# A change to a kernel

A Trainium2 kernel in Tile. Each change is traced through the code before it is run; then its result is given, and at the end why.

## The inputs

From the reference program:

~~~python
D_MODEL = 1024
BATCH = 1
SEQ = 256
DEPTH = 2
CTX_LEN = 256
GRID_W = 64
N_MIXERS = 4
Q_BLOCK = 128
ROPE_THETA = 10000.0
NORM_EPS = 1e-6
N_MOD = 9
D_FF = 2816
NEG_INF = -1e30
DA_QK_DIM = 64
DA_HEADS = D_MODEL // (2 * DA_QK_DIM)
DA_V_DIM = 2 * DA_QK_DIM
DA_QKV = 2 * DA_HEADS * 2 * DA_QK_DIM + DA_HEADS * DA_V_DIM
GA_HEAD_DIM = 128
GA_HEADS = D_MODEL // GA_HEAD_DIM
GA_KV_HEADS = 2
MLA_HEADS = 16
MLA_Q_RANK = 256
MLA_KV_RANK = 128
MLA_NOPE_DIM = 64
MLA_ROPE_DIM = 32
MLA_V_DIM = 64
SWA_HEAD_DIM = 64
SWA_HEADS = D_MODEL // SWA_HEAD_DIM
SWA_KV_HEADS = 2
WINDOW = 128
BAND = Q_BLOCK + 2 * WINDOW
ROPE_THETA_2 = 500000.0
ROPE_DIM = 16
DSA_HEADS = 8
DSA_HEAD_DIM = 64
DSA_NOPE_DIM = DSA_HEAD_DIM - ROPE_DIM
DSA_KV_RANK = 128
DSA_V_DIM = 64
IDX_HEADS = 4
IDX_DIM = 64
INDEX_TOPK = 256
SB_HEADS = 8
SB_HEAD_DIM = 64
ML_HEADS = 4
ML_HEAD_DIM = 128
ML_CHUNK = 64
ML_CONV = 4
N_BRANCHES = 3
BRANCH_WIDTH = 512
DSA_Q_WIDTH = DSA_HEADS * DSA_HEAD_DIM
def setup_inputs(seed=0):
    out = dict(first_inputs(seed))
    for name, value in second_inputs(seed + 1).items():
        if name != "x":
            out[name + "_2"] = value
    return out
def setup_inputs(seed=0):
    import zlib
    import numpy as np
    out = dict(_drawn_inputs(seed))
    spreads = {}
    factors = {'da_subln': 4.095,
     'ga_q_norm': 8.0,
     'ga_k_norm': 8.0,
     'dsa_kv_norm_w_2': 8.0,
     'ml_i_bias_2': 182.065,
     'ml_f_bias_2': 3.047,
     'ml_norm_w_2': 8.0,
     'norm_w_2': 4.714,
     'final_norm_w_2': 22.691}
    for name, (base, spread) in spreads.items():
        noise = np.random.default_rng([zlib.crc32(name.encode()), seed]).standard_normal(out[name].shape)
        drawn = base * np.exp(spread * noise) if base else spread * noise
        out[name] = __import__('jax').numpy.asarray(drawn.astype(out[name].dtype))
    for name, factor in factors.items():
        out[name] = (out[name] * factor).astype(out[name].dtype)
    return out
~~~

## The kernel

This version passes the check below. Parts that the changes do not touch are left out, as marked.

~~~python
import numpy as np
import concourse.bass as bass
from concourse import mybir
F32 = mybir.dt.float32
F32R = mybir.dt.float32r
AF = mybir.ActivationFunctionType
ALU = mybir.AluOpType
AX = mybir.AxisListType
PSUM = bass.MemoryType.PSUM
D = 1024
KC = 8
DFF = 2816
EPS = 1e-6
LAMBDA_INIT = 0.8 - 0.6
PSUM_TAGS = ({"p": 2, "s": 2, "a": 2, "o": 1, "f": 1}, {"p": 2, "s": 2, "a": 1, "b": 3})
PSUM_OF = {}
for _t, _n in (("p", "psq psk psv pstok psvec pscond"), ("s", "psS psst pslam"), ("ps", "psg psy psG"), ("o", "pso psR"),
               ("f", "psada"), ("of", "psQ psO"), ("a", "psrot psvt pspt psot psadt psqs")):
    PSUM_OF.update({(0, n): _t for n in _n.split()})
for _t, _n in (("p", "psp psckv"), ("s", "psL psI psR psst psol"), ("a", "psrot psvec psiw psct psuk psqa psdt psya psf"),
               ("b", "pstk psz psC psyb pscm psmS psn psyc psgt")):
    PSUM_OF.update({(1, n): _t for n in _n.split()})
SBUF_TAGS = ({"y": 9, "t": 3, "P": 4},
             {"d": 10, "e": 7, "m": 7, "t": 1, "th": 2, "E": 3, "br": 4, "mg": 3, "z": 2, "mix": 4})
SBUF_OF = {}
for _t, _n in (("y", "y q kk v"), ("t", "sg g adasb vT trot osq o ksq qsq lr lp vr crow csil"), ("P", "P0 P1 PT P adaw"),
               ("d", "kz iq kR sc csq ck dq qa olat dPT ya"), ("e", "sbq sbk sbv sbvt yb"), ("m", "mlu mlth mlv wt hn yc"),
               ("th", "th tho uk ukT"), ("E", "rl dE"), ("br", "bh bl"), ("mg", "mg"), ("z", "z"), ("mix", "acc")):
    SBUF_OF.update({n: _t for n in _n.split()})
PASSES = ((0, 6), (6, 14), (14, 22))
HALF = (slice(0, 256), slice(256, 512))
def rows_of(ap, p=128):
    return ap.rearrange("(k p) c -> p k c", p=p)
class Block:
    def __init__(self, tc, I, out, probe=None):
        self.tc, self.nc, self.I, self.out, self.probe = tc, tc.nc, I, out, probe
        self.turns, self.feeds = {}, []
    def load(self, src, nk, cols):
        raw = self.rawp.tile([128, 8, 256], F32, name="raw", tag="raw")
        self.nc.sync.dma_start(raw[:, 0:nk, 0:cols], src.rearrange("(k p) c -> p k c", p=128))
        return raw
    def unit(self, raw, nk, c0, cols=128):
        nc = self.nc
        wh = self.wp.tile([128, 8, cols], F32R, name="wh", tag=f"wh{cols}")
        wl = self.wp.tile([128, 8, cols], F32R, name="wl", tag=f"wl{cols}")
        r = raw[:, 0:nk, c0:c0 + cols]
        nc.scalar.copy(wh[:, 0:nk, :], r)
        nc.vector.tensor_sub(wl[:, 0:nk, :], r, wh[:, 0:nk, :].bitcast(F32))
        return wh, wl
    def mm3(self, ps, w, k, xh, xl, first, last):
        mm = self.nc.tensor.matmul
        wh, wl = w
        mm(ps, lhsT=wh[:, k, :], rhs=xh, start=first, stop=False)
        mm(ps, lhsT=wh[:, k, :], rhs=xl, start=False, stop=False)
        mm(ps, lhsT=wl[:, k, :], rhs=xh, start=False, stop=last)
    def split(self, hi, lo, src):
        self.nc.scalar.copy(hi, src)
        self.nc.vector.tensor_sub(lo, src, hi.bitcast(F32))
    def setup(self):
        nc, I, cp = self.nc, self.I, self.cp
        self.ident = cp.tile([128, 128], F32, name="ident")
        nc.sync.dma_start(self.ident, I['k_ident'])
        self.ones = cp.tile([128, 128], F32, name="ones")
        nc.vector.memset(self.ones, 1.0)
        self.perm2 = cp.tile([128, 128], F32, name="perm2")
        self.neghalf = cp.tile([128, 16], F32, name="neghalf")
        nc.vector.memset(self.neghalf, -0.5)
        crow = self.t2("crow")[0:16, 0:128]
        nc.scalar.dma_start(crow[0:8, :], I['c'].rearrange("o (k p) -> (o k) p", p=128))
        nc.scalar.dma_start(crow[8:16, :], I['c_ctx'].rearrange("(k p) -> k p", p=128))
        csil = self.t2("csil")[0:16, 0:128]
        nc.scalar.activation(csil, crow, AF.Silu)
        ps = self.pst("pscond")
        nc.tensor.transpose(ps[:, 0:16], csil, self.ident[0:16, 0:16])
        self.cst = cp.tile([128, 8, 32], F32, name="cst")
        nc.vector.memset(self.cst, 0.0)
        nc.vector.tensor_copy(self.cst[:, :, 0:2], ps[:, 0:16].rearrange("p (c k) -> p k c", c=2))
        self.adab = self.vecs([I['ada_b'][i].rearrange("(r p) -> r p", p=128) for i in range(2)], "adab")
        self.ng = self.vecs([I['norm_g'].rearrange("i j (r p) -> (i j r) p", p=128)], "ng")
        self.mT = [cp.tile([128, 72, 2], F32, name=f"mT{i}") for i in range(2)]
    def more_vecs(self, ws, name):
        v = self.vecs([a for _, a in ws], name)
        o = 0
        for n, a in ws:
            self.col[n] = v[:, o:o + a.shape[0]]
            o += a.shape[0]
    def vecs(self, aps, name):
        nc = self.nc
        n = sum(a.shape[0] for a in aps)
        dst = (self.small if self.phase else self.cp).tile([128, n], F32, name=name)
        o = 0
        todo = list(aps)
        while todo:
            rows = self.t2("vr")
            r = 0
            while todo and r + todo[0].shape[0] <= 128:
                a = todo.pop(0)
                nc.scalar.dma_start(rows[r:r + a.shape[0], 0:128], a)
                r += a.shape[0]
# ... lines 100 to 102 left out
            o += r
        return dst
    def adaln(self, i, grp, whole=False):
        nc = self.nc
        cols = min(2048, 9 * D - grp * 2048)
        nj = cols // 512
        st = {}
        def load(k):
            src = self.I['ada_w'][i, k * 128:(k + 1) * 128, grp * 2048:grp * 2048 + cols]
            if whole:
                rv = self.rawp.tile([128, 8, 256], F32, name="raw", tag="raw").rearrange("p a b -> p (a b)")
                nc.sync.dma_start(rv[:, 0:cols], src)
                st[k] = [rv[:, 512 * j:512 * (j + 1)] for j in range(nj)]
            else:
                st[k] = [self.t2("adaw") for j in range(nj)]
                for j in range(nj):
                    nc.sync.dma_start(st[k][j], src[:, 512 * j:512 * (j + 1)])
        def step(k):
            if k == 0:
                st['ps'] = self.pst("psada")
            for j in range(nj):
                nc.tensor.matmul(st['ps'][32 * j:32 * j + 32, :], lhsT=self.cst[:, k, :], rhs=st[k][j],
                                 start=k == 0, stop=k == 7, tile_position=(0, 32 * j))
        def finish():
            np_ = 32 * nj
            sb = self.t2("adasb")
            nc.vector.tensor_copy(sb[0:np_, :], st['ps'][0:np_, :])
            pt = self.pst("psadt")
            for q in range(4):
                nc.tensor.transpose(pt[:, q * 128:q * 128 + np_], sb[0:np_, q * 128:(q + 1) * 128], self.ident[0:np_, 0:np_])
            for q in range(4):
                src = pt[:, q * 128:q * 128 + np_].rearrange("p (j r) -> p j r", r=32)[:, :, 0:2]
                c0 = grp * 16 + q
                dst = self.mT[i][:, c0:c0 + 4 * nj - 3:4, :]
                b = self.adab[:, 72 * i + c0:72 * i + c0 + 4 * nj - 3:4].unsqueeze(2).to_broadcast([128, nj, 2])
                nc.vector.tensor_tensor(dst, src, b, ALU.add)
        return ([lambda: load(0)] + [lambda k=k: (step(k), load(k + 1)) for k in range(7)] + [lambda: (step(7), finish())])
    def gtab(self, i, kind, k):
        nc = self.nc
        t = self.gp.tile([128, 8, 2], F32, name="gt", tag="gt")
        if kind == 'pre':
            j, gi, add, mul = k + 1, {0: 0, 3: 2, 6: 4}[k], 1.0, 1.0
        else:
            j, gi, add, mul = k + 2, {0: 1, 3: 3, 6: 5}[k], 0.0, (1.0 if k == 3 else 0.5)
        g = self.ng[:, (i * 6 + gi) * 8:(i * 6 + gi) * 8 + 8].unsqueeze(2).to_broadcast([128, 8, 2])
        nc.vector.tensor_scalar(t, self.mT[i][:, j * 8:j * 8 + 8, :], add, mul, ALU.add, ALU.mult)
        nc.vector.tensor_tensor(t, t, g, ALU.mult)
        return t
    def rstd_rows(self, acc, n=256, mean=1.0 / D):
        nc = self.nc
        nt = n // 128
        ps = self.pst("psst")
        for t in range(nt):
            nc.tensor.matmul(ps[:, t:t + 1], lhsT=acc[:, t * 128:(t + 1) * 128], rhs=self.ones[:, 0:1])
        var = self.tp.tile([128, 4], F32, name="var", tag="var", bufs=4)
        nc.vector.tensor_scalar(var[:, 0:nt], ps[:, 0:nt], mean, EPS, ALU.mult, ALU.add)
        rs = self.tp.tile([128, 4], F32, name="rs", tag="rs", bufs=4)
        nc.gpsimd.tensor_tensor(rs[:, 0:nt], var[:, 0:nt], self.neghalf[:, 0:nt], ALU.pow)
        R = self.pst("psR")
        for t in range(nt):
            dg = self.tp.tile([128, 128], F32, name="dg", tag="dg", bufs=4)
            nc.vector.tensor_scalar(dg, self.ident, rs[:, t:t + 1], None, ALU.mult)
            nc.tensor.matmul(R[:, t * 128:(t + 1) * 128], lhsT=self.ones, rhs=dg)
        return R
    def sumsq(self, src_of, hf, tag):
        nc = self.nc
        acc = self.tp.tile([128, 256], F32, name="acc", tag=tag, bufs=2)
        for c in range(KC):
            if c == 0:
                nc.scalar.activation(acc, src_of(c), AF.Square)
            else:
                sq = self.tp.tile([128, 256], F32, name="sq", tag="sq", bufs=2)
                nc.scalar.activation(sq, src_of(c), AF.Square)
                nc.vector.tensor_add(acc, acc, sq)
        return acc
    def post_norm(self, hf, G):
        nc = self.nc
        s = HALF[hf]
        acc = self.sumsq(lambda c: self.y[c][:, s], hf, "acc")
        R = self.rstd_rows(acc)
        for c in range(KC):
            t = self.tp.tile([128, 256], F32, name="t", tag="t", bufs=4)
            nc.vector.scalar_tensor_tensor(t, self.y[c][:, s], G[:, c, hf:hf + 1], R[:, 0:256], ALU.mult, ALU.mult)
            (nc.vector if c % 2 else nc.gpsimd).tensor_tensor(self.h[hf][c], self.h[hf][c], t, ALU.add)
    def pre_norm(self, hf, G, mT, k):
        nc = self.nc
        s = HALF[hf]
        acc = self.sumsq(lambda c: self.h[hf][c], hf, "acc")
        R = self.rstd_rows(acc)
        for c in range(KC):
            t = self.tp.tile([128, 256], F32, name="t", tag="t", bufs=4)
            g = G[:, c, hf:hf + 1] if mT is not None else G[:, c:c + 1]
            nc.vector.scalar_tensor_tensor(t, self.h[hf][c], g, R[:, 0:256], ALU.mult, ALU.mult)
            if mT is None:
                nc.scalar.copy(self.xh[c][:, s], t)
                nc.vector.tensor_sub(self.xl[c][:, s], t, self.xh[c][:, s].bitcast(F32))
            else:
                B = mT[:, k * 8 + c, hf:hf + 1]
                nc.scalar.activation(self.xh[c][:, s], t, AF.Identity, bias=B)
                nc.vector.scalar_tensor_tensor(self.xl[c][:, s], t, B, self.xh[c][:, s].bitcast(F32), ALU.add, ALU.subtract)
    def new_x(self, n=512):
        self.xh = [self.xp.tile([128, n], F32R, name=f"xh{c}", tag=f"xh{c}") for c in range(KC)]
        self.xl = [self.xp.tile([128, n], F32R, name=f"xl{c}", tag=f"xl{c}") for c in range(KC)]
    def new_y(self):
        self.y = [self.t2("y") for c in range(KC)]
    def ffn(self, i, f, halves, done, fill=()):
        nc, I = self.nc, self.I
        w_in, w_out = I['ffn_w_in'][i, f], I['ffn_w_out'][i, f]
        n = 256 * len(halves)
        self.new_y()
        self.fill = list(fill)
        self.places = DFF // 128 + 4 * len(PASSES) - 2
        for pi, (p0, p1) in enumerate(PASSES):
            nk = p1 - p0
            gh, gl = {}, {}
            for c in range(p0, p1, 2):
                rg = self.load(w_in[:, c * 128:c * 128 + 256], 8, 256)
                ru = self.load(w_in[:, DFF + c * 128:DFF + c * 128 + 256], 8, 256)
                tiles = []
                order = []
                for j in range(2):
                    for raw in (rg, ru):
                        w = self.unit(raw, 8, j * 128)
                        ps = self.pst("psg")
                        tiles.append((w, ps))
                if c == 0:
                    for hf in halves:
                        s = HALF[hf]
                        for k in range(KC):
                            for w, ps in tiles:
                                self.mm3(ps[:, s], w, k, self.xh[k][:, s], self.xl[k][:, s], k == 0, k == 7)
                for j in range(2):
                    if c > 0:
                        for w, ps in tiles[2 * j:2 * j + 2]:
                            for k in range(KC):
                                self.mm3(ps[:, 0:n], w, k, self.xh[k][:, 0:n], self.xl[k][:, 0:n], k == 0, k == 7)
                    pg, pu = tiles[2 * j][1], tiles[2 * j + 1][1]
                    sg = self.t2("sg")
                    nc.scalar.activation(sg[:, 0:n], pg[:, 0:n], AF.Silu)
                    g = self.t2("g")
                    nc.vector.tensor_mul(g[:, 0:n], sg[:, 0:n], pu[:, 0:n])
                    a = self.sp.tile([128, 512], F32R, name="gh", tag="slot")
                    b = self.sp.tile([128, 512], F32R, name="gl", tag="slot")
                    nc.vector.tensor_copy(a[:, 0:n], g[:, 0:n])
                    nc.vector.tensor_sub(b[:, 0:n], g[:, 0:n], a[:, 0:n].bitcast(F32))
                    gh[c + j], gl[c + j] = a, b
                    self.place()
            last = pi == len(PASSES) - 1
            self.wout(w_out[p0 * 128:p1 * 128], [gh[k] for k in range(p0, p1)], [gl[k] for k in range(p0, p1)], halves,
                      pi == 0, done if last else None)
    def place(self):
        n = -(-len(self.fill) // max(self.places, 1))
        self.places -= 1
        for _ in range(n):
            self.fill.pop(0)()
    def wout(self, w, oh, ol, halves, first, done=None):
        nc, nk = self.nc, len(oh)
        n = 256 * len(halves)
        split = done is not None and len(halves) == 2
        for cp, cols in ((0, 2), (2, 2), (4, 4)) if split else ((0, 2), (2, 2), (4, 2), (6, 2)):
            us = []
            for c in range(cp, cp + cols, 2):
                raw = self.load(w[:, c * 128:c * 128 + 256], nk, 256)
                us += [self.unit(raw, nk, j * 128) for j in range(2)]
            for s in ([HALF[h] for h in halves] if cols == 4 else [slice(0, n)]):
                for j in range(cols):
                    ps = self.pst("psy")[:, 0:s.stop - s.start]
                    y = self.y[cp + j][:, s]
                    for k in range(nk):
                        self.mm3(ps, us[j], k, oh[k][:, s], ol[k][:, s], k == 0, k == nk - 1)
                    if first:
                        nc.scalar.copy(y, ps)
                    else:
                        nc.vector.tensor_add(y, y, ps)
                if cols == 4:
                    done(s.start // 256)
            if cols == 2:
                self.place()
        if done and not split:
            done(0)
    def proj(self, ps, w, xs, sls, nk=8):
        for s in sls:
            for k in range(nk):
                self.mm3(ps[:, s], w, k, xs[0][k][:, s], xs[1][k][:, s], k == 0, k == nk - 1)
    def t2(self, name, dt=F32):
        tag = SBUF_OF[name]
        return self.yp.tile([128, 512], dt, name=name, tag=tag, bufs=SBUF_TAGS[self.phase][tag])
    def pst(self, name):
        key = (self.phase, name)
        n = self.turns[key] = self.turns.get(key, -1) + 1
        tag = PSUM_OF[key][n % len(PSUM_OF[key])]
        return self.psA.tile([128, 512], F32, name=name, tag=tag, bufs=PSUM_TAGS[self.phase][tag])
    def tiny(self, name, n=8):
        return self.tp.tile([128, 16], F32, name=name, tag="tiny", bufs=32)[:, 0:n]
    def rope(self, x, n, perm, cs):
        nc = self.nc
        ps = self.pst("psrot")
        nc.tensor.matmul(ps[:, 0:n * 256], lhsT=perm, rhs=x)
        v = lambda a: a.rearrange("p (n t) -> p n t", t=256)
        cos = cs[:, 0:1, :].to_broadcast([128, n, 256])
        sin = cs[:, 1:2, :].to_broadcast([128, n, 256])
        tr = self.t2("trot")
        nc.vector.tensor_tensor(v(tr[:, 0:n * 256]), v(ps[:, 0:n * 256]), sin, ALU.mult)
        nc.gpsimd.tensor_tensor(v(x), v(x), cos, ALU.mult)
        nc.vector.tensor_add(x, x, tr[:, 0:n * 256])
    def load_cs(self, name):
        t = self.cp.tile([128, 2, 256], F32, name="cs", tag="cs")
        self.nc.sync.dma_start(t, self.I[name])
        return t
    def rsqrt(self, ss, n, mean, name):
        nc = self.nc
        var = self.tiny("var" + name, n)
        nc.vector.tensor_scalar(var, ss, mean, EPS, ALU.mult, ALU.add)
        rs = self.tiny("rs" + name, n)
        nc.gpsimd.tensor_tensor(rs, var, self.neghalf[:, 0:n], ALU.pow)
        return rs
    def da(self, done):
        nc, I = self.nc, self.I
        w = I['da_w_in'][0]
        self.perm2 = self.cp.tile([128, 128], F32, name="perm2")
        nc.scalar.dma_start(self.perm2, I["k_perm2"])
        self.col = {}
        self.more_vecs((('da_subln', I['da_subln']), ('ga_q_norm', I['ga_q_norm']), ('ga_k_norm', I['ga_k_norm'])), "misc1")
        cs = self.load_cs('k_cs_da')
        lr = self.t2("lr")[0:1, 0:256]
        nc.sync.dma_start(lr, I['da_lambda'].rearrange("o a b -> o (a b)"))
        l4 = lr.rearrange("o (a b) -> o a b", b=64)
        lp = self.t2("lp")[0:1, 0:128].rearrange("o (a b) -> o a b", b=64)
        nc.vector.tensor_mul(lp, l4[:, 0:4:2, :], l4[:, 1:4:2, :])
        ls = self.cp.tile([1, 4], F32, name="ls")
        nc.vector.tensor_reduce(ls[:, 0:2], lp, AX.X, ALU.add)
        nc.scalar.activation(ls[:, 0:2], ls[:, 0:2], AF.Exp)
        nc.vector.tensor_sub(ls[:, 2:3], ls[:, 1:2], ls[:, 0:1])
        nc.vector.tensor_scalar(ls[:, 2:3], ls[:, 2:3], -LAMBDA_INIT, None, ALU.add)
        pl = self.pst("pslam")
        nc.tensor.matmul(pl[:, 0:1], lhsT=self.ones[0:1, :], rhs=ls[:, 2:3])
        lam = self.cp.tile([128, 2], F32, name="lam")
        nc.vector.memset(lam[:, 0:1], 1.0)
        nc.vector.tensor_copy(lam[:, 1:2], pl[:, 0:1])
        sub = self.cp.tile([128, 1], F32, name="sub")
        nc.vector.tensor_scalar(sub, self.col['da_subln'], 1.0 - LAMBDA_INIT, None, ALU.mult)
        us = {}
        def front(h):
            if h % 2 == 0:
                raws = [self.load(w[:, g * 1024 + h * 128:g * 1024 + h * 128 + 256], 8, 256) for g in range(3)]
                for j in range(2):
                    us[h + j] = [self.unit(raw, 8, j * 128) for raw in raws]
            pqkv = [self.pst(n) for n in ("psq", "psk", "psv")]
            for s in (HALF if h == 0 else (slice(0, 512),)):
                for ps, u in zip(pqkv, us[h]):
                    self.proj(ps, u, (self.xh, self.xl), [s])
            q, kk = self.t2("q"), self.t2("kk")
            nc.scalar.mul(q, pqkv[0], 0.125)
            nc.scalar.copy(kk, pqkv[1])
            v = self.vtok(pqkv[2], self.t2("v"))
            self.rope(q[:, 0:256], 1, self.perm2, cs)
            self.rope(kk[:, 0:256], 1, self.perm2, cs)
            return q, kk, v
        oh, ol = [], []
        nxt = front(0)
        for h in range(8):
            cur = nxt
            if h < 7:
                nxt = front(h + 1)
            a, b = self.da_head(cur, lam, sub)
            oh.append(a)
            ol.append(b)
        self.new_y()
        self.wout(I['da_w_out'][0], oh, ol, (0, 1), True, done)
    def vtok(self, psv, v):
        nc = self.nc
        vT = self.t2("vT")
        nc.scalar.copy(vT, psv)
        pt = self.pst("psvt")
        for t in range(4):
            nc.tensor.transpose(pt[:, t * 128:(t + 1) * 128], vT[:, t * 128:(t + 1) * 128], self.ident)
        nc.vector.tensor_copy(v, pt)
        return v
    def da_head(self, qkv, lam, sub):
        nc = self.nc
        q, kk, v = qkv
        po = self.pst("pso")
        for qt in range(4):
            nk = 512 if qt < 2 else 256
            k0 = 512 - nk
            S = [self.pst("psS") for c in range(2)]
            nm = self.tiny("nm", 2)
            for c in range(2):
                r = slice(64 * c, 64 * c + 64)
                nc.tensor.matmul(S[c][:, 0:nk], lhsT=q[r, qt * 128:qt * 128 + 128], rhs=kk[r, k0:512])
            for c in range(2):
                nc.vector.tensor_reduce(nm[:, c:c + 1], S[c][:, 0:nk], AX.X, ALU.max, negate=True)
            sm = self.tiny("sm", 2)
            P = [self.t2("P0"), self.t2("P1")]
            for c in range(2):
                nc.scalar.activation(P[c][:, 0:nk], S[c][:, 0:nk], AF.Exp, bias=nm[:, c:c + 1], accum_out=sm[:, c:c + 1])
            rr = self.tiny("rr", 2)
            nc.vector.reciprocal(rr, sm)
            nc.vector.tensor_mul(rr, rr, lam)
            nc.vector.tensor_scalar(P[0][:, 0:nk], P[0][:, 0:nk], rr[:, 0:1], None, ALU.mult)
            nc.vector.scalar_tensor_tensor(P[0][:, 0:nk], P[1][:, 0:nk], rr[:, 1:2], P[0][:, 0:nk], ALU.mult, ALU.add)
            pt = self.pst("pspt")
            for kt in range(nk // 128):
                nc.tensor.transpose(pt[:, kt * 128:(kt + 1) * 128], P[0][:, kt * 128:(kt + 1) * 128], self.ident)
            PT = self.t2("PT")
            nc.scalar.copy(PT[:, 0:nk], pt[:, 0:nk])
            for kt in range(nk // 128):
                vk = k0 + kt * 128
                nc.tensor.matmul(po[:, qt * 128:qt * 128 + 128], lhsT=PT[:, kt * 128:(kt + 1) * 128],
                                 rhs=v[:, vk:vk + 128], start=kt == 0, stop=kt == nk // 128 - 1)
        o = self.t2("o")
        sq = self.t2("osq")
        ss = self.tiny("ss", 4)
        v4 = lambda a: a.rearrange("p (t d) -> p t d", d=128)
        nc.scalar.activation(sq, po, AF.Square)
        nc.vector.tensor_reduce(ss, v4(sq), AX.X, ALU.add)
        rs = self.rsqrt(ss, 4, 1.0 / 128, "o")
        nc.vector.tensor_tensor(v4(o), v4(po), rs.unsqueeze(2).to_broadcast([128, 4, 128]), ALU.mult)
        pt = self.pst("psot")
        for t in range(4):
            nc.tensor.transpose(pt[:, t * 128:(t + 1) * 128], o[:, t * 128:(t + 1) * 128], self.ident)
        a = self.sp.tile([128, 512], F32R, name="oh", tag="slot")
        b = self.sp.tile([128, 512], F32R, name="ol", tag="slot")
        nc.scalar.activation(a, pt, AF.Identity, scale=sub)
        nc.vector.scalar_tensor_tensor(b, pt, sub, a.bitcast(F32), ALU.mult, ALU.subtract)
        return a, b
    def ga(self, done):
        nc, I = self.nc, self.I
        w = I['ga_w_in'][0]
        cs = self.load_cs('k_cs_ga')
        gq, gk = self.col['ga_q_norm'], self.col['ga_k_norm']
        rk = self.load(w[:, 1024:1280], 8, 256)
        rv = self.load(w[:, 1280:1536], 8, 256)
        us = [[self.unit(raw, 8, j * 128) for raw in (rk, rv)] for j in range(2)]
        kvps = [[self.pst("psk"), self.pst("psv")] for j in range(2)]
        for hf in range(2):
            for j in range(2):
                for ps, u in zip(kvps[j], us[j]):
                    self.proj(ps, u, (self.xh, self.xl), [HALF[hf]])
        kv = []
        for j in range(2):
            psk, psv = kvps[j]
            k = self.sp.tile([128, 512], F32, name="gk", tag="slot")
            sq = self.t2("ksq")
            nc.scalar.activation(sq, psk, AF.Square)
            R = self.rstd_rows(sq, 512, 1.0 / 128)
            nc.scalar.activation(k, psk, AF.Identity, scale=gk)
            nc.vector.tensor_tensor(k, k, R[:, 0:512], ALU.mult)
            self.rope(k[:, 0:256], 1, self.perm2, cs)
            v = self.vtok(psv, self.sp.tile([128, 512], F32, name="gv", tag="slot"))
            kv.append((k, v))
        us = {}
        def front(h):
            if h % 2 == 0:
                raw = self.load(w[:, h * 128:h * 128 + 256], 8, 256)
                for j in range(2):
                    us[h + j] = self.unit(raw, 8, j * 128)
            psq = self.pst("psq")
            self.proj(psq, us[h], (self.xh, self.xl), [HALF[0]])
            q = self.t2("q")[:, 0:256]
            nc.scalar.activation(q, psq[:, 0:256], AF.Identity, scale=gq)
            sq = self.t2("qsq")
            nc.scalar.activation(sq[:, 0:256], psq[:, 0:256], AF.Square)
            pss = self.pst("psqs")
            for t in range(2):
                nc.tensor.matmul(pss[:, t:t + 1], lhsT=sq[:, t * 128:(t + 1) * 128], rhs=self.ones[:, 0:1])
            rq = self.rsqrt(pss[:, 0:2], 2, 1.0 / 128, "q")
            nc.vector.tensor_scalar(rq, rq, 128.0 ** -0.5, None, ALU.mult)
            self.rope(q, 1, self.perm2, cs)
            return q, rq
        def back(q, rq, k, v):
            nm, sm, rr = self.tiny("nm", 2), self.tiny("sm", 2), self.tiny("rr", 2)
            Ps = []
            S = [self.pst("psS") for t in range(2)]
            for t in range(2):
                nc.tensor.matmul(S[t], lhsT=q[:, t * 128:(t + 1) * 128], rhs=k)
                nc.vector.tensor_reduce(nm[:, t:t + 1], S[t], AX.X, ALU.max, negate=True)
            nc.vector.tensor_mul(nm, nm, rq)
            for t in range(2):
                P = self.t2("P")
                nc.scalar.activation(P, S[t], AF.Exp, bias=nm[:, t:t + 1], scale=rq[:, t:t + 1],
                                     accum_out=sm[:, t:t + 1])
                Ps.append(P)
            nc.vector.reciprocal(rr, sm)
            for t in range(2):
                nc.vector.tensor_scalar(Ps[t], Ps[t], rr[:, t:t + 1], None, ALU.mult)
            po = self.pst("pso")
            for kp in range(2):
                pt = self.pst("pspt")
                for kt in range(2):
                    for t in range(2):
                        nc.tensor.transpose(pt[:, kt * 256 + t * 128:kt * 256 + t * 128 + 128],
                                            Ps[t][:, (2 * kp + kt) * 128:(2 * kp + kt) * 128 + 128], self.ident)
                PT = self.t2("PT")
                nc.scalar.copy(PT, pt)
                for kt in range(2):
                    kk = 2 * kp + kt
                    nc.tensor.matmul(po[:, 0:256], lhsT=v[:, kk * 128:(kk + 1) * 128], rhs=PT[:, kt * 256:(kt + 1) * 256],
                                     start=kk == 0, stop=kk == 3)
            ab = self.sp.tile([128, 512], F32R, name="ohl", tag="slot")
# ... lines 503 to 506 left out
        nxt = front(0)
# ... lines 508 to 515 left out
        self.wout(I['ga_w_out'][0], oh, ol, (0,), True, done)
    def pair(self, raw, nk=8, x=None, c0=0):
        xh, xl = x or (self.xh, self.xl)
        ps = self.pst("psp")
        us = [self.unit(raw, nk, c0 + j * 128) for j in range(2)]
        for j in range(2):
            for k in range(nk):
                self.mm3(ps[:, j * 256:(j + 1) * 256], us[j], k, xh[k], xl[k], k == 0, k == nk - 1)
        return ps
    def silu_gate(self, ps, name):
        nc = self.nc
        th = self.t2("th")
        nc.scalar.activation(th, ps, AF.Tanh, scale=0.5)
        z = self.t2(name)
        nc.vector.scalar_tensor_tensor(z, th, 1.0, ps, ALU.add, ALU.mult)
        return z
    def branch_split(self, src):
        a, b = self.t2("bh", F32R), self.t2("bl", F32R)
        self.nc.vector.tensor_copy(a, src)
        self.nc.vector.tensor_sub(b, src, a.bitcast(F32))
        return a, b
    def hybrid(self, l):
# ... lines 538 to 545 left out
        rc = self.big.tile([128, 8, 76], F32, name="rc", tag="rc")
        nc.sync.dma_start(rc[:, :, 0:68], rows_of(w_in[:, 912:980]))
        nc.sync.dma_start(rc[:, :, 68:76], rows_of(w_in[:, 5076:5084]))
        rm = [self.big.tile([128, 8, 128], F32, name="rm", tag=t) for t in ("sbz", "sbe")]
# ... lines 550 to 554 left out
        ps = self.pst("psp")
# ... lines 556 to 562 left out
        ps = self.pair(self.load(w_in[:, 656:912], 8, 256))
        nc.scalar.copy(iq, ps)
        cs = self.cs2
# ... lines 566 to 570 left out
        iw = self.small.tile([128, 2, 4], F32, name="iw")
# ... lines 572 to 577 left out
        ig = self.small.tile([4, 256], F32, name="ig")
        fg = self.small.tile([4, 256], F32, name="fg")
# ... lines 580 to 588 left out
        R = self.rstd_rows(sq[:, 0:256], 256, 1.0 / 128)
# ... lines 590 to 607 left out
        uv = self.big.tile([128, 8, 64], F32, name="uv", tag="uv")
# ... lines 609 to 615 left out
        for cp in range(2):
# ... lines 617 to 628 left out
            for t in range(2):
                nk = 128 * (t + 1)
                L = [self.pst("psL")[:, 0:2 * nk].rearrange("p (h k) -> p h k", k=nk) for e in range(2)]
# ... lines 632 to 638 left out
                E = []
# ... lines 640 to 650 left out
                for st in range(t + 1):
# ... lines 652 to 654 left out
                    PT = self.t2("dPT")
# ... lines 656 to 700 left out
        for dp in range(4):
            for i in range(2):
                a = self.xp.tile([128, 256], F32R, name=f"xh{2 * dp + i}", tag=f"xh{2 * dp + i}")
                b = self.xp.tile([128, 256], F32R, name=f"xl{2 * dp + i}", tag=f"xl{2 * dp + i}")
# ... lines 705 to 716 left out
        nk = 128 * (t + 1)
        ps = [self.pst("psI").rearrange("p (h k) -> p h k", h=2) for e in range(2)]
# ... lines 719 to 737 left out
    def tok_rows(self, src, dst_of, n=2):
        nc = self.nc
        for t in range(2):
            pt = self.pst("pstk")
            for c in range(4):
                nc.tensor.transpose(pt[:, c * 128:(c + 1) * 128], src[c // 2][:, (c % 2) * 256 + t * 128:(c % 2) * 256 + t * 128 + 128], self.ident)
            dst_of(t, pt)
    def stick(self, l):
# ... lines 746 to 758 left out
        for hg in range(2):
            z = self.big.tile([128, 4, 384], F32, name="sbz", tag="sbz")
            e = self.big.tile([128, 4, 384], F32, name="sbe", tag="sbe")
# ... lines 762 to 799 left out
    def mlstm(self, l, ig, fg):
# ... lines 801 to 803 left out
        qk = []
# ... lines 805 to 824 left out
        va = self.big.tile([128, 2, 4, 129], F32, name="va", tag="va")
        nc.gpsimd.memset(va[:, :, :, 128:129], 1.0)
        self.tok_rows(v, lambda t, pt: nc.vector.tensor_copy(va[:, t, :, 0:128], pt.rearrange("p (h d) -> p h d", d=128)))
        sm4 = lambda n: self.small.tile([4, 256], F32, name=n)
# ... lines 829 to 844 left out
        gm = self.small.tile([128, 2, 8], F32, name="gm")
# ... lines 846 to 848 left out
        for hp in range(2):
            pso = self.pst("psyc")
            for hh in range(2):
# ... lines 852 to 871 left out
                st = self.tp.tile([128, 2, 6], F32, name="bst", tag="bst")
                mv = self.tp.tile([128, 2, 2], F32, name="bmv", tag="bmv")
# ... lines 874 to 896 left out
    def final(self):
        nc = self.nc
        acc = self.sumsq(lambda c: self.h[0][c], 0, "acc")
        R = self.rstd_rows(acc)
        G = self.col['final']
        o = [self.big.tile([128, 1024], F32, name=f"fo{t}", tag=("sbz", "sbe")[t]) for t in range(2)]
        for c4 in range(2):
            ps = [self.pst(n) for n in ("psz", "psC")]
            for c in range(c4 * 4, c4 * 4 + 4):
                t_ = self.tp.tile([128, 256], F32, name="t", tag="t", bufs=4)
# ... lines 907 to 909 left out
            for t in range(2):
                nc.scalar.copy(o[t][:, c4 * 512:(c4 + 1) * 512], ps[t])
        for t in range(2):
            nc.sync.dma_start(self.out[0, t * 128:(t + 1) * 128, :], o[t])
    def load_tokens(self):
        nc, I = self.nc, self.I
        self.h = [[self.hp.tile([128, 256], F32, name=f"hx{c}") for c in range(KC)],
                  [self.hcp.tile([128, 256], F32, name=f"hc{c}") for c in range(KC)]]
        for t in range(4):
            src = I['x'] if t < 2 else I['ctx']
            for c4 in range(2):
                rv = self.sp.tile([128, 512], F32, name="tok", tag="slot")
# ... lines 922 to 925 left out
                for c in range(4):
                    nc.vector.tensor_copy(self.h[t // 2][c4 * 4 + c][:, (t % 2) * 128:(t % 2 + 1) * 128], ps[:, c * 128:(c + 1) * 128])
    def between(self, post, pre):
        st = {}
        def done(hf):
            if not st:
                st['post'] = self.gtab(post[0], 'post', post[1])
                if pre:
                    st['pre'] = self.gtab(pre[0], 'pre', pre[1])
                    self.new_x()
            self.post_norm(hf, st['post'])
            if pre:
                self.pre_norm(hf, st['pre'], self.mT[pre[0]], pre[1])
        return done
    def first_block(self):
        both = (0, 1)
        fill = lambda *gs: sum([self.adaln(i, g) for i, g in gs], [])
        for f in self.adaln(0, 0, True):
            f()
        self.load_tokens()
        G = self.gtab(0, 'pre', 0)
        self.new_x()
        for hf in both:
            self.pre_norm(hf, G, self.mT[0], 0)
        self.ffn(0, 0, both, self.between((0, 0), (0, 3)), fill((0, 1), (0, 2), (0, 3), (0, 4)))
        self.dumph('h1_0')
        self.da(self.between((0, 3), (0, 6)))
        self.dump('ya_0', self.y)
        self.ffn(0, 1, both, self.between((0, 6), (1, 0)), fill((1, 0), (1, 1)))
        self.dumph('h3_0')
        self.ffn(1, 0, both, self.between((1, 0), (1, 3)), fill((1, 2), (1, 3), (1, 4)))
        self.ga(self.between((1, 3), (1, 6)))
        self.ffn(1, 1, (0,), self.between((1, 6), None))
        self.dumph('h3_1')
    def run(self):
        tc, nc, I = self.tc, self.nc, self.I
        from contextlib import ExitStack
        with ExitStack() as es:
            pool = lambda name, bufs, st=es, **kw: st.enter_context(tc.tile_pool(name=name, bufs=bufs, **kw))
# ... lines 965 to 967 left out
            with ExitStack() as e1:
                self.phase, self.fill, self.places = 0, [], 0
                self.psA = pool("ps", 1, e1, space=PSUM)
                self.wp = pool("w", 5, e1)
                self.rawp = pool("raw", 3, e1)
                self.hcp = pool("hc", 1, e1)
                self.xp = pool("x", 1, e1)
                self.gp = pool("gt", 3, e1)
                self.sp = pool("slot", 16, e1)
                self.yp = pool("y", 1, e1)
                self.setup()
# ... lines 979 to 993 left out
    def setup2(self):
# ... lines 995 to 1000 left out
        self.negones = self.small.tile([128, 128], F32, name="negones")
        nc.vector.memset(self.negones, -1.0)
        for n in ("permh", "negtri", "sel4"):
            src = I["k_" + n]
            t = self.small.tile(list(src.shape), F32, name=n)
            nc.scalar.dma_start(t, src)
            setattr(self, n, t)
        self.cs2 = self.small.tile([128, 2, 256], F32, name="cs2")
        nc.sync.dma_start(self.cs2, I['k_cs_2'])
        self.gbias = self.small.tile([4, 2, 2], F32, name="gbias")
# ... lines 1011 to 1013 left out
        self.one4 = self.small.tile([4, 1], F32, name="one4")
        nc.vector.memset(self.one4, 1.0)
        self.zero4 = self.small.tile([4, 1], F32, name="zero4")
        nc.vector.memset(self.zero4, 0.0)
    def dump(self, name, tiles):
        if self.probe and name in self.probe:
            d = self.probe[name]
            for c, t in enumerate(tiles):
                t = t.bitcast(F32) if t.dtype == F32R else t
                self.nc.sync.dma_start(d[c * 128:(c + 1) * 128, :], t[:, 0:d.shape[1]])
    def dump2(self, name, tiles):
        if self.probe and name in self.probe:
            d = self.probe[name]
            for c in range(4):
                self.nc.sync.dma_start(d[c * 128:(c + 1) * 128, :], tiles[c // 2][:, (c % 2) * 256:(c % 2) * 256 + 256])
    def dumph(self, name):
        if self.probe and name in self.probe:
            d = self.probe[name]
            for hf in range(d.shape[1] // 256):
                for c in range(KC):
                    self.nc.sync.dma_start(d[c * 128:(c + 1) * 128, HALF[hf]], self.h[hf][c])
_INS = ['x', 'c', 'ctx', 'c_ctx', 'ada_w', 'ada_b', 'norm_g', 'ffn_w_in', 'ffn_w_out', 'da_w_in', 'da_lambda', 'da_subln',
# ... lines 1036 to 1038 left out
def constants():
# ... lines 1040 to 1042 left out
    def axial(dim):
        n = dim // 4
        fr = (f(10000.0) ** (-np.arange(n, dtype=f) / f(n))).astype(f)
        row, colp = (pos // 64).astype(f), (pos % 64).astype(f)
        ang = np.concatenate([row[:, None] * fr, colp[:, None] * fr], -1).astype(f)
        ang = np.tile(np.repeat(ang, 2, axis=1), (1, 128 // dim)).T
        return np.ascontiguousarray(np.stack([np.cos(ang), np.sin(ang)], 1).astype(f))
# ... lines 1050 to 1055 left out
    k['k_cs_2'] = np.ascontiguousarray(np.stack([np.tile(c, (2, 1)), np.tile(s, (2, 1))], 1))
# ... lines 1057 to 1070 left out
def arrays(inputs):
    a = {n: np.ascontiguousarray(inputs[n]) for n in _INS}
    a.update(constants())
    return a
def kernel(**inputs):
    import concourse.bacc as bacc
    import concourse.tile as tile
    from concourse.bass_utils import run_bass_kernel_spmd
    nc = bacc.Bacc("TRN2", target_bir_lowering=False, num_devices=1)
    arrs = {f"in_{n}": a for n, a in arrays(inputs).items()}
    I = {n[3:]: nc.dram_tensor(n, a.shape, mybir.dt.from_np(a.dtype), kind="ExternalInput").ap() for n, a in arrs.items()}
    out = nc.dram_tensor("out_0", (1, 256, D), F32, kind="ExternalOutput").ap()
    with tile.TileContext(nc) as tc:
        Block(tc, I, out).run()
    r = run_bass_kernel_spmd(nc, [arrs], core_ids=[0])
    return r.results[0]["out_0"]
~~~

## The check

Each version is built for the chip and then run in the instruction-level simulator with its race detector on. The run must end, and the outputs must be finite and agree with the reference within bounds. A version can fail by a data race, a semaphore race, a deadlock, NaN or inf, wrong values, a read of memory that it has not written, or a refusal by the build. The simulator fills memory that was never written with NaN and refuses most reads of bytes that still belong to an earlier tile. Tile gives a tile its slot at its first write; tiles of one tag take their slots in the order in which the code first writes them, while other ready work may be reordered; a deadlock over slots is found when the kernel is built. The race detector takes semaphore waits and drains, with what follows from them, as order. Queue order serves between TensorE's matmuls and transposes, except in the row-tile case below; on another engine it does not order a compute instruction's write after an earlier compute instruction's read, whatever the distance. It also counts as data races, when nothing orders them, two engines on one PSUM bank and 32-partition quadrant, reads included; two matmuls from different row tiles of one tiling mode into one bank and quadrant; and two Pool instructions in which different Q7 cores both read or both write the same 16 partitions, the cores being counted from each operand's start partition. A wait on an engine's compute instruction covers its earlier compute instructions. Most reads of SBUF or PSUM bytes last written under another tensor's name are refused, padding included.

## Change 1, to the kernel above

~~~diff
--- before.py
+++ after.py
@@ -20,10 +20,10 @@
 for _t, _n in (("p", "psp psckv"), ("s", "psL psI psR psst psol"), ("a", "psrot psvec psiw psct psuk psqa psdt psya psf"),
                ("b", "pstk psz psC psyb pscm psmS psn psyc psgt")):
     PSUM_OF.update({(1, n): _t for n in _n.split()})
-SBUF_TAGS = ({"y": 9, "t": 3, "P": 4},
+SBUF_TAGS = ({"y": 10, "t": 4, "P": 4, "W": 4},
              {"d": 10, "e": 7, "m": 7, "t": 1, "th": 2, "E": 3, "br": 4, "mg": 3, "z": 2, "mix": 4})
 SBUF_OF = {}
-for _t, _n in (("y", "y q kk v"), ("t", "sg g adasb vT trot osq o ksq qsq lr lp vr crow csil"), ("P", "P0 P1 PT P adaw"),
+for _t, _n in (("y", "y q qh ql kh kl v"), ("W", "adaw"), ("t", "q0 k0 sg g adasb vT trot osq o ksq qsq lr lp vr crow csil"), ("P", "P0 P1 PT P"),
                ("d", "kz iq kR sc csq ck dq qa olat dPT ya"), ("e", "sbq sbk sbv sbvt yb"), ("m", "mlu mlth mlv wt hn yc"),
                ("th", "th tho uk ukT"), ("E", "rl dE"), ("br", "bh bl"), ("mg", "mg"), ("z", "z"), ("mix", "acc")):
     SBUF_OF.update({n: _t for n in _n.split()})
@@ -123,10 +123,12 @@
             for j in range(nj):
                 nc.tensor.matmul(st['ps'][32 * j:32 * j + 32, :], lhsT=self.cst[:, k, :], rhs=st[k][j],
                                  start=k == 0, stop=k == 7, tile_position=(0, 32 * j))
+        def take():
+            st['sb'] = self.t2("adasb")
+            nc.vector.tensor_copy(st['sb'][0:32 * nj, :], st['ps'][0:32 * nj, :])
         def finish():
             np_ = 32 * nj
-            sb = self.t2("adasb")
-            nc.vector.tensor_copy(sb[0:np_, :], st['ps'][0:np_, :])
+            sb = st['sb']
             pt = self.pst("psadt")
             for q in range(4):
                 nc.tensor.transpose(pt[:, q * 128:q * 128 + np_], sb[0:np_, q * 128:(q + 1) * 128], self.ident[0:np_, 0:np_])
@@ -136,7 +138,7 @@
                 dst = self.mT[i][:, c0:c0 + 4 * nj - 3:4, :]
                 b = self.adab[:, 72 * i + c0:72 * i + c0 + 4 * nj - 3:4].unsqueeze(2).to_broadcast([128, nj, 2])
                 nc.vector.tensor_tensor(dst, src, b, ALU.add)
-        return ([lambda: load(0)] + [lambda k=k: (step(k), load(k + 1)) for k in range(7)] + [lambda: (step(7), finish())])
+        return ([lambda: load(0)] + [lambda k=k: (step(k), load(k + 1)) for k in range(7)] + [lambda: (step(7), take()), finish])
     def gtab(self, i, kind, k):
         nc = self.nc
         t = self.gp.tile([128, 8, 2], F32, name="gt", tag="gt")
@@ -251,7 +253,7 @@
             self.wout(w_out[p0 * 128:p1 * 128], [gh[k] for k in range(p0, p1)], [gl[k] for k in range(p0, p1)], halves,
                       pi == 0, done if last else None)
     def place(self):
-        n = -(-len(self.fill) // max(self.places, 1))
+        n = -(-len(self.fill) // max(self.places, 1)) if self.fill else 0
         self.places -= 1
         for _ in range(n):
             self.fill.pop(0)()
@@ -280,6 +282,17 @@
                 self.place()
         if done and not split:
             done(0)
+    def feed(self, n):
+        while n and self.feeds:
+            try:
+                next(self.feeds[0])
+                n -= 1
+            except StopIteration:
+                self.feeds.pop(0)
+    def proj_steps(self, ps, w, xs, n, nk=8):
+        for k in range(nk):
+            self.mm3(ps[:, 0:n], w, k, xs[0][k][:, 0:n], xs[1][k][:, 0:n], k == 0, k == nk - 1)
+            yield
     def proj(self, ps, w, xs, sls, nk=8):
         for s in sls:
             for k in range(nk):
@@ -341,38 +354,66 @@
         nc.vector.tensor_copy(lam[:, 1:2], pl[:, 0:1])
         sub = self.cp.tile([128, 1], F32, name="sub")
         nc.vector.tensor_scalar(sub, self.col['da_subln'], 1.0 - LAMBDA_INIT, None, ALU.mult)
-        us = {}
+        raws, us, qkv = {}, {}, {}
+        def load(p):
+            raws[p] = [self.load(w[:, g * 1024 + p * 256:g * 1024 + p * 256 + 256], 8, 256) for g in range(3)]
         def front(h):
-            if h % 2 == 0:
-                raws = [self.load(w[:, g * 1024 + h * 128:g * 1024 + h * 128 + 256], 8, 256) for g in range(3)]
-                for j in range(2):
-                    us[h + j] = [self.unit(raw, 8, j * 128) for raw in raws]
-            pqkv = [self.pst(n) for n in ("psq", "psk", "psv")]
-            for s in (HALF if h == 0 else (slice(0, 512),)):
-                for ps, u in zip(pqkv, us[h]):
-                    self.proj(ps, u, (self.xh, self.xl), [s])
-            q, kk = self.t2("q"), self.t2("kk")
-            nc.scalar.mul(q, pqkv[0], 0.125)
-            nc.scalar.copy(kk, pqkv[1])
-            v = self.vtok(pqkv[2], self.t2("v"))
-            self.rope(q[:, 0:256], 1, self.perm2, cs)
-            self.rope(kk[:, 0:256], 1, self.perm2, cs)
-            return q, kk, v
+            us = [self.unit(raws[h // 2][g], 8, (h % 2) * 128) for g in range(3)]
+            ps = [self.pst("psq"), self.pst("psk")]
+            ready = []
+            for g in range(3):
+                if g == 2:
+                    ps.append(self.pst("psv"))
+                for k in range(KC):
+                    if h == 0:
+                        break
+                    self.mm3(ps[g], us[g], k, self.xh[k], self.xl[k], k == 0, k == 7)
+                    if k == 3 and ready:
+                        ready.pop()()
+                    yield
+                if h == 0 and g == 1:
+                    for s in HALF:
+                        for g2 in range(2):
+                            self.proj(ps[g2], us[g2], (self.xh, self.xl), [s])
+                if h == 0 and g == 2:
+                    self.proj(ps[2], us[2], (self.xh, self.xl), [slice(0, 512)])
+                if g < 2:
+                    ready.append(self.da_qk(ps[g], "qk"[g], 0.125 if g == 0 else 1.0, cs, qkv.setdefault(h, [])))
+            for f in ready:
+                f()
+            if h % 2 and h < 7:
+                load(h // 2 + 1)
+            vT = self.t2("vT")
+            nc.scalar.copy(vT, ps[2])
+            qkv[h].append(self.vtok(vT, self.t2("v")))
+            yield
         oh, ol = [], []
-        nxt = front(0)
+        load(0)
+        for _ in front(0):
+            pass
+        self.places = 32
         for h in range(8):
-            cur = nxt
             if h < 7:
-                nxt = front(h + 1)
-            a, b = self.da_head(cur, lam, sub)
+                self.feeds.append(front(h + 1))
+            a, b = self.da_head(qkv.pop(h), lam, sub)
+            self.feed(99)
             oh.append(a)
             ol.append(b)
         self.new_y()
         self.wout(I['da_w_out'][0], oh, ol, (0, 1), True, done)
-    def vtok(self, psv, v):
-        nc = self.nc
-        vT = self.t2("vT")
-        nc.scalar.copy(vT, psv)
+    def da_qk(self, ps, name, scale, cs, out):
+        nc = self.nc
+        x = self.t2(name + "0")
+        nc.scalar.mul(x, ps, scale)
+        def rest():
+            self.rope(x[:, 0:256], 1, self.perm2, cs)
+            a, b = self.t2(name + "h", F32R), self.t2(name + "l", F32R)
+            nc.scalar.copy(a, x)
+            nc.vector.tensor_sub(b, x, a.bitcast(F32))
+            out.append((a, b))
+        return rest
+    def vtok(self, vT, v):
+        nc = self.nc
         pt = self.pst("psvt")
         for t in range(4):
             nc.tensor.transpose(pt[:, t * 128:(t + 1) * 128], vT[:, t * 128:(t + 1) * 128], self.ident)
@@ -380,16 +421,20 @@
         return v
     def da_head(self, qkv, lam, sub):
         nc = self.nc
-        q, kk, v = qkv
+        (qh, ql), (kh, kl), v = qkv
         po = self.pst("pso")
         for qt in range(4):
             nk = 512 if qt < 2 else 256
             k0 = 512 - nk
+            qs = slice(qt * 128, qt * 128 + 128)
             S = [self.pst("psS") for c in range(2)]
             nm = self.tiny("nm", 2)
-            for c in range(2):
-                r = slice(64 * c, 64 * c + 64)
-                nc.tensor.matmul(S[c][:, 0:nk], lhsT=q[r, qt * 128:qt * 128 + 128], rhs=kk[r, k0:512])
+            for i, (a, b) in enumerate(((qh, kh), (qh, kl), (ql, kh))):
+                for c in range(2):
+                    r = slice(64 * c, 64 * c + 64)
+                    nc.tensor.matmul(S[c][:, 0:nk], lhsT=a[r, qs], rhs=b[r, k0:512], start=i == 0, stop=i == 2)
+            self.feed(4)
+            self.place()
             for c in range(2):
                 nc.vector.tensor_reduce(nm[:, c:c + 1], S[c][:, 0:nk], AX.X, ALU.max, negate=True)
             sm = self.tiny("sm", 2)
@@ -406,9 +451,10 @@
                 nc.tensor.transpose(pt[:, kt * 128:(kt + 1) * 128], P[0][:, kt * 128:(kt + 1) * 128], self.ident)
             PT = self.t2("PT")
             nc.scalar.copy(PT[:, 0:nk], pt[:, 0:nk])
+            self.feed(2)
             for kt in range(nk // 128):
                 vk = k0 + kt * 128
-                nc.tensor.matmul(po[:, qt * 128:qt * 128 + 128], lhsT=PT[:, kt * 128:(kt + 1) * 128],
+                nc.tensor.matmul(po[:, qs], lhsT=PT[:, kt * 128:(kt + 1) * 128],
                                  rhs=v[:, vk:vk + 128], start=kt == 0, stop=kt == nk // 128 - 1)
         o = self.t2("o")
         sq = self.t2("osq")
@@ -449,7 +495,9 @@
             nc.scalar.activation(k, psk, AF.Identity, scale=gk)
             nc.vector.tensor_tensor(k, k, R[:, 0:512], ALU.mult)
             self.rope(k[:, 0:256], 1, self.perm2, cs)
-            v = self.vtok(psv, self.sp.tile([128, 512], F32, name="gv", tag="slot"))
+            vT = self.t2("vT")
+            nc.scalar.copy(vT, psv)
+            v = self.vtok(vT, self.sp.tile([128, 512], F32, name="gv", tag="slot"))
             kv.append((k, v))
         us = {}
         def front(h):
@@ -947,13 +995,14 @@
         self.new_x()
         for hf in both:
             self.pre_norm(hf, G, self.mT[0], 0)
-        self.ffn(0, 0, both, self.between((0, 0), (0, 3)), fill((0, 1), (0, 2), (0, 3), (0, 4)))
+        self.ffn(0, 0, both, self.between((0, 0), (0, 3)), fill((0, 1), (0, 2)))
         self.dumph('h1_0')
+        self.fill = fill((0, 3), (0, 4), (1, 0), (1, 1), (1, 2), (1, 3), (1, 4))
         self.da(self.between((0, 3), (0, 6)))
         self.dump('ya_0', self.y)
-        self.ffn(0, 1, both, self.between((0, 6), (1, 0)), fill((1, 0), (1, 1)))
+        self.ffn(0, 1, both, self.between((0, 6), (1, 0)))
         self.dumph('h3_0')
-        self.ffn(1, 0, both, self.between((1, 0), (1, 3)), fill((1, 2), (1, 3), (1, 4)))
+        self.ffn(1, 0, both, self.between((1, 0), (1, 3)))
         self.ga(self.between((1, 3), (1, 6)))
         self.ffn(1, 1, (0,), self.between((1, 6), None))
         self.dumph('h3_1')
~~~

### Trace

1. The diff, hunk by hunk.
 - SBUF_TAGS phase 0: "y" 9→10, "t" 3→4, new "W" 4, and "P" stays 4. SBUF_OF: `adaw` moves to "W"; `qh ql kh kl` join "y"; `q0 k0` join "t"; `kk` goes.
 - adaln: `take()` copies psada to `adasb`, and `finish` becomes its own fill item.
 - place(): zero pops when the fill list is empty.
 - New `feed` and `proj_steps`.
 - da: `front` becomes a generator; raw loads move to `load(p)`; the first head is run out before the loop; `places = 32`.
 - New `da_qk`: a scalar copy out of PSUM, then a deferred rope and hi/lo split. `vtok` takes a ready `vT`.
 - da_head: three F32R score matmuls per half, with `feed` and `place` calls.
 - ga: `vT` is built before `vtok`.
 - first_block: seven ada groups move into da.

2. SBUF space. Six more slots of 2048 bytes add 12288 bytes per partition. Visible tiles in bytes:
 - w: 5·8192 = 40960; raw: 3·8192 = 24576; hx and hc: 16384.
 - x: 16·2048 = 32768; gt: 192; slot: 16·2048 = 32768; y pool: 22·2048 = 45056. Subtotal 192704.
 - tp: var and rs 256 (taking 32 bytes each), dg 2048, acc 2048, sq 2048, t 4096, tiny 2048, bst and bmv 192, together 12736.
 - cp: ident, ones and perm2 1536, neghalf 64, cst 1024, adab 576, ng 384, mT 1152, cs 2048, four small ones 128, together 6912.
 The sum is 212352. The Trainium skill's SBUF page gives about 208 KiB usable, which is 212992 bytes. That leaves a few hundred bytes, assuming one buffer in cp and two in tp. The pool lines in `run` are partly left out, so the fit is narrow but not contradicted.

3. The ada work in the first ffn. fill((0,1),(0,2)) gives 2·10 = 20 items; places = 22 + 12 − 2 = 32. ceil(20/32) = 1 item per place, so all 20 are popped. Before the first `done`, gtab reads post j=2 (columns 16..23) and pre j=4 (32..39), and pre_norm reads B at 24..31. Groups 0, 1 and 2 cover columns 0..47. Every column is written.

4. Does `take` leave psada or `adasb` dangling? The last step item is `(step(7), take())`, and the next item is `finish`, reading `st['sb']`. Rows 0:32·nj are written and only those are transposed. For group 4, cols = 1024 and nj = 2, giving 64 rows on both sides. psada has one buffer; the next group's step(0) comes after this copy in code order. Closed.

5. Ada work in da. Seven groups give 70 items; 8 heads · 4 tiles = 32 places. The first place pops ceil(70/32) = 3, and the rounding up empties the list by the last. After that, `self.fill` is empty and place() pops nothing in wout. The `done` of da reads post j=5 (40..47) and pre j=7 and k=6 (48..63), written by group 3 inside da. The W tag holds 4 tiles per load, and step(k) reads them before load(k+1) in code order.

6. "y" slots in da. One head holds qh, ql, kh, kl and v: five. Head h and front(h+1) together hold ten of ten. front(h+2) starts only after da_head(h) has been written out in code. No cycle shows here.

7. front for a middle head, h=3. ps holds psq and psk, both tag "p" (2 slots). g=0: matmuls k = 0..7 fill psq, one yield each. Then `da_qk(ps[0], "q", 0.125, ...)` reads psq with scalar.mul. g=1: at k==3 the deferred rope runs; after k=7 da_qk reads psk. At g=2 psv needs a "p" slot, and psq's reader is already written. The generator has 24 yields plus one at the end; da_head asks for 4·(4+2) = 24, and `feed(99)` finishes it before qkv.pop(3). Order is sound for h ≥ 1.

8. front(0), run by `for _ in front(0): pass`. What fills psq and psk there?
 - g=0: `for k in range(KC): if h == 0: break` leaves at k=0, so no mm3 is issued.
 - `if h == 0 and g == 1` is false at g=0, and so is the g == 2 test.
 - `if g < 2: ready.append(self.da_qk(ps[g], ...))` then runs with g=0.
 Is da_qk lazy about its source? Its body runs `x = self.t2(name + "0")` and `nc.scalar.mul(x, ps, scale)` at once; only `rest` is deferred. So the read of ps[0], all [128, 512], is recorded here.

9. Could psq have been written earlier? `ps = [self.pst("psq"), self.pst("psk")]` makes fresh tiles a few lines above, with only `unit` calls before, and those write SBUF wh/wl. The projections into ps[0] are in the g == 1 branch: `for s in HALF: for g2 in range(2): self.proj(ps[g2], ...)`. They follow the scalar.mul in code. Dependencies are drawn from that order, so the multiply does not wait for these matmuls; they come after it as writes after a read. psk is fine: its da_qk call comes after the g == 1 projections. psv is filled in the g == 2 branch before its copy. Only q of head 0 is hit.

10. What does the early read meet? The psq tile has had no write under its name. If it has a bank at all, that bank last held a "p" tile of another name or an earlier ffn product, whose bytes still count as that tile's. The check refuses such a read. Nothing later repairs it: rest() ropes the same q0, and qh and ql come from it. If the read were allowed, head 0 would get a wrong q.

11. Remaining places. The score matmuls use F32R on both sides with K = 64 at partitions 0 and 64. The two row tiles write separate psS tiles, hence separate banks, with start at i=0 and stop at i=2. In ga, `vT` is written before the transpose, and the "q" name remains. raws for pair p+1 load after the units of head 2p+1. None of these fails.

12. Weighing. The narrow SBUF sum is a possible refusal but adds up to fit on the printed lines. The read of psq in front(0) is certain on every schedule, since it is in the code order itself: the copy out precedes the only matmuls that fill the tile. It should appear as a read of a tile never written. A build-side stop over a tile with no slot at its read is the nearest other form. Forecast: the version fails with a read of unwritten memory.

Verdict before the run: it reads memory that it has not written, or goes out of bounds (chance of passing: 4 in 100).

### Result

The version read memory that it had not written, or went out of bounds.

~~~text
RuntimeError: Attempt to read data for psum tensor psq_3389 (id: 105) accessed memory that's potentially conflicting with
  - psy_2781 (line 307, 
~~~

## Trying a fix

Steps 8 to 10 hold. psq_3389 (id 105) is head 0's tile, read by `nc.scalar.mul(x, ps, scale)` before its projections; psy_2781, line 307, is the older "p" product still owning the bytes. The message is cut after 307. Both head-0 projections belong before the first `da_qk`.

~~~diff
--- before.py
+++ after.py
@@ -372,5 +372,5 @@
                         ready.pop()()
                     yield
-                if h == 0 and g == 1:
+                if h == 0 and g == 0:
                     for s in HALF:
                         for g2 in range(2):
~~~

With the branch at g == 0, both halves of psq and psk are written before either `da_qk` reads them; psv still comes after both reads are recorded, so two "p" slots serve. The tile count and SBUF total do not change, and q0, k0 and one trot fit the four "t" slots. What remains is a second fault in the interleaved later heads that the first stop hid; the slot counts recounted there show none. Chance of passing: 88 in 100.

The patched version passed the check.

The pass confirms that head 0's projections now precede both copies, and that no second fault lay behind the first stop; it was not run on a chip. The patch cures the fault: the multiply now depends on the matmuls that fill its tile. It adds no order beyond that dependence and gives up no part of the change. `psk` and `psv` were already filled before their copies, so no other place needs mending.

## Why change 1 failed

The rule that decides the case comes from the check and the message: most reads, this `nc.scalar.mul` among them, are refused while their bytes belong to an earlier tile. Tile draws dependencies from code order, so it adds no wait on matmuls that stand later. Before the change, the whole projection loop stood before `nc.scalar.mul(q, pqkv[0], 0.125)`. A chip would be harmed: by the Trainium skill's PSUM page nothing resets PSUM data, so head 0's q would be made from stale values (not run).

The trace in hindsight. Steps 8 to 10 decided it. Step 10 also foresaw "an earlier ffn product" as the old owner, which the message bears out.

The result settles the space doubt of step 2, whose sum of 212352 bytes rested partly on pool lines left out of `run`: the program was built. It also settles step 10's "If it has a bank at all" and step 12's build-side stop. The pass of the patched version bears out step 11, that none of the remaining places fails.

To carry over. When a loop is turned into a generator with a special first trip, run that trip by hand and check that each PSUM tile's filling matmuls stand in code before the helper that copies it out, noting which part of the helper runs at once and which is deferred.
